# Moving the second half of the neighbourhood-attention gate columns from filler products into the paired Winograd projection jobs, with the retention fill counts adjusted

A Trainium2 kernel in Tile, reviewed for correctness before it was run.

## The reference

~~~python
import math
import jax, jax.numpy as jnp
from jax import lax
import numpy as np
D_MODEL = 1024
BATCH = 1
SEQ = 1024
DEPTH = 1
RET_HEADS = 4
RET_QK_DIM = 128
RET_V_DIM = 256
RET_CHUNK = 128
RET_QK_W = RET_HEADS * RET_QK_DIM
RET_V_W = RET_HEADS * RET_V_DIM
NA_HEADS = 8
NA_HEAD_DIM = 64
NA_W = NA_HEADS * NA_HEAD_DIM
GRID_W = 64
NA_WIN_ROWS = 8
NA_WIN_COLS = 16
NA_Q_BLOCK_COLS = 16
NA_K_BLOCK_COLS = 32
NA_REL_ROWS = 2 * NA_WIN_ROWS - 1
NA_REL_COLS = 2 * NA_WIN_COLS - 1
D_FF = 2816
RMS_EPS = 1e-6
ROPE_BASE = 10000.0
NEG_INF = -1e30
MIX_SPLITS = (RET_QK_W, RET_QK_W, RET_V_W, RET_V_W, NA_W, NA_W, NA_W, D_MODEL, D_MODEL)
MIX_IN_W = sum(MIX_SPLITS)
kernel_name = "hybrid_retention_natten_macaron_block"
def _rms_norm(x, gain):
    xf = x.astype(jnp.float32)
    y = xf * lax.rsqrt(jnp.mean(xf * xf, axis=-1, keepdims=True) + RMS_EPS)
    return (y * gain.astype(jnp.float32)).astype(x.dtype)
def _swiglu(x, w_in, w_out):
    g, u = jnp.split(x @ w_in, 2, axis=-1)
    return (jax.nn.silu(g) * u) @ w_out
def _rotary(x, pos):
    half = x.shape[-1] // 2
    inv = 1.0 / (ROPE_BASE ** jnp.linspace(0.0, 1.0, half, dtype=jnp.float32))
    ang = pos[:, None] * inv[None, :]
    cos, sin = jnp.cos(ang), jnp.sin(ang)
    x1, x2 = x[..., :half], x[..., half:]
    return jnp.concatenate([x1 * cos - x2 * sin, x1 * sin + x2 * cos], axis=-1)
def _retention_one_dir(q, k, v, log_gamma, strict):
    B, H, S, DK = q.shape
    DV = v.shape[-1]
    C = RET_CHUNK
    N = S // C
    qc = q.reshape(B, H, N, C, DK)
    kc = k.reshape(B, H, N, C, DK)
    vc = v.reshape(B, H, N, C, DV)
    idx = jnp.arange(C, dtype=jnp.float32)
    diff = idx[:, None] - idx[None, :]
    lower = (diff > 0) if strict else (diff >= 0)
    intra = jnp.where(lower[None], jnp.exp(log_gamma[:, None, None] * jnp.where(lower, diff, 0.0)[None]), 0.0)
    scores = jnp.einsum('bhnqd,bhnkd->bhnqk', qc, kc) * intra[None, :, None]
    inner = jnp.einsum('bhnqk,bhnkv->bhnqv', scores, vc)
    k_dec = jnp.exp(log_gamma[:, None] * (C - 1 - idx)[None, :])
    upd = jnp.einsum('bhnkd,bhnkv->nbhdv', kc * k_dec[None, :, None, :, None], vc)
    chunk_dec = jnp.exp(log_gamma * C)[None, :, None, None]
    def step(state, u):
        return chunk_dec * state + u, state
    _, prev = lax.scan(step, jnp.zeros((B, H, DK, DV), jnp.float32), upd)
    q_dec = jnp.exp(log_gamma[:, None] * (idx + 1.0)[None, :])
    cross = jnp.einsum('bhnqd,nbhdv->bhnqv', qc * q_dec[None, :, None, :, None], prev)
    return (inner + cross).reshape(B, H, S, DV)
def _bidirectional_retention(q, k, v, decay_fwd_logit, decay_bwd_logit):
    lg_f = jax.nn.log_sigmoid(decay_fwd_logit.astype(jnp.float32))
    lg_b = jax.nn.log_sigmoid(decay_bwd_logit.astype(jnp.float32))
    y_f = _retention_one_dir(q, k, v, lg_f, strict=False)
    flip = lambda a: jnp.flip(a, axis=2)
    y_b = flip(_retention_one_dir(flip(q), flip(k), flip(v), lg_b, strict=True))
    return y_f + y_b
def _neighborhood_attention(q, k, v, rel_bias):
    B, S, NH, DH = q.shape
    rows = S // GRID_W
    kr = min(NA_WIN_ROWS, rows)
    ncb = GRID_W // NA_Q_BLOCK_COLS
    qg = (q * (DH ** -0.5)).reshape(B, rows, GRID_W, NH, DH)
    kg = k.reshape(B, rows, GRID_W, NH, DH)
    vg = v.reshape(B, rows, GRID_W, NH, DH)
    c0 = jnp.arange(ncb, dtype=jnp.int32) * NA_Q_BLOCK_COLS
    q_cols = c0[:, None] + jnp.arange(NA_Q_BLOCK_COLS, dtype=jnp.int32)[None, :]
    key_cols = (jnp.clip(c0 - NA_WIN_COLS // 2, 0, GRID_W - NA_K_BLOCK_COLS)[:, None]
                + jnp.arange(NA_K_BLOCK_COLS, dtype=jnp.int32)[None, :])
    win_start = jnp.clip(q_cols - NA_WIN_COLS // 2, 0, GRID_W - NA_WIN_COLS)
    kcb = key_cols[:, None, :]
    col_mask = (kcb >= win_start[:, :, None]) & (kcb < win_start[:, :, None] + NA_WIN_COLS)
    col_idx = jnp.clip(kcb - q_cols[:, :, None] + NA_WIN_COLS - 1, 0, NA_REL_COLS - 1)
    def row_block(r):
        rs = jnp.clip(r - kr // 2, 0, rows - kr)
        q_r = lax.dynamic_index_in_dim(qg, r, axis=1, keepdims=False).reshape(B, ncb, NA_Q_BLOCK_COLS, NH, DH)
        k_blk = lax.dynamic_slice_in_dim(kg, rs, kr, axis=1)[:, :, key_cols]
        v_blk = lax.dynamic_slice_in_dim(vg, rs, kr, axis=1)[:, :, key_cols]
        s = jnp.einsum('bnqhd,brnkhd->bhnqrk', q_r, k_blk).astype(jnp.float32)
        row_idx = rs + jnp.arange(kr, dtype=jnp.int32) - r + NA_WIN_ROWS - 1
        bias = rel_bias[:, row_idx[None, None, :, None], col_idx[:, :, None, :]].astype(jnp.float32)
        s = jnp.where(col_mask[:, :, None, :], s + bias, NEG_INF)
        p = jax.nn.softmax(s.reshape(B, NH, ncb, NA_Q_BLOCK_COLS, kr * NA_K_BLOCK_COLS), axis=-1)
        p = p.reshape(s.shape).astype(v.dtype)
        o = jnp.einsum('bhnqrk,brnkhd->bnqhd', p, v_blk)
        return o.reshape(B, GRID_W, NH, DH)
    out = lax.map(row_block, jnp.arange(rows, dtype=jnp.int32))
    return out.transpose(1, 0, 2, 3, 4).reshape(B, S, NH * DH)
def _token_mixing(u, w_in, decay_fwd, decay_bwd, rel_bias, w_ret_out, w_na_out, w_out, pos):
    B, S, _ = u.shape
    points = [sum(MIX_SPLITS[:i + 1]) for i in range(len(MIX_SPLITS) - 1)]
    rq, rk, rv, rg, nq, nk, nv, g_ret, g_na = jnp.split(u @ w_in, points, axis=-1)
    heads = lambda a, d: a.reshape(B, S, RET_HEADS, d).transpose(0, 2, 1, 3).astype(jnp.float32)
    q = _rotary(heads(rq, RET_QK_DIM), pos)
    k = _rotary(heads(rk, RET_QK_DIM), pos) * (RET_QK_DIM ** -0.5)
    y = _bidirectional_retention(q, k, heads(rv, RET_V_DIM), decay_fwd, decay_bwd)
    y = y * lax.rsqrt(jnp.mean(y * y, axis=-1, keepdims=True) + RMS_EPS)
    y = y.transpose(0, 2, 1, 3).reshape(B, S, RET_V_W).astype(u.dtype)
    y_ret = (jax.nn.silu(rg) * y) @ w_ret_out
    na_heads = lambda a: a.reshape(B, S, NA_HEADS, NA_HEAD_DIM)
    y_na = _neighborhood_attention(na_heads(nq), na_heads(nk), na_heads(nv), rel_bias) @ w_na_out
    merged = jax.nn.sigmoid(g_ret) * y_ret + jax.nn.sigmoid(g_na) * y_na
    return merged @ w_out
def setup_inputs(seed: int = 0) -> dict:
    key = jax.random.key(seed)
    ks = jax.random.split(key, 20)
    f32 = jnp.float32
    def w(k, shape, fan_in):
        return jax.random.normal(k, (DEPTH,) + shape, f32) * (fan_in ** -0.5)
    def gain(k):
        return 1.0 + 0.05 * jax.random.normal(k, (DEPTH, D_MODEL), f32)
    gamma0 = 1.0 - 2.0 ** (-5.0 - np.arange(RET_HEADS, dtype=np.float32))
    logit0 = jnp.asarray(np.log(gamma0 / (1.0 - gamma0)), f32)
    return {
        "x": jax.random.normal(ks[0], (BATCH, SEQ, D_MODEL), f32),
        "ffn1_pre_norm": gain(ks[1]),
        "ffn1_w_in": w(ks[2], (D_MODEL, 2 * D_FF), D_MODEL),
        "ffn1_w_out": w(ks[3], (D_FF, D_MODEL), D_FF),
        "ffn1_post_norm": gain(ks[4]),
        "mix_pre_norm": gain(ks[5]),
        "w_mix_in": w(ks[6], (D_MODEL, MIX_IN_W), D_MODEL),
        "ret_decay_fwd": logit0[None] + 0.1 * jax.random.normal(ks[7], (DEPTH, RET_HEADS), f32),
        "ret_decay_bwd": logit0[None] + 0.1 * jax.random.normal(ks[8], (DEPTH, RET_HEADS), f32),
        "na_rel_bias": 0.02 * jax.random.normal(ks[9], (DEPTH, NA_HEADS, NA_REL_ROWS, NA_REL_COLS), f32),
        "w_ret_out": w(ks[10], (RET_V_W, D_MODEL), RET_V_W),
        "w_na_out": w(ks[11], (NA_W, D_MODEL), NA_W),
        "w_mix_out": w(ks[12], (D_MODEL, D_MODEL), D_MODEL),
        "mix_post_norm": gain(ks[13]),
        "ffn2_pre_norm": gain(ks[14]),
        "ffn2_w_in": w(ks[15], (D_MODEL, 2 * D_FF), D_MODEL),
        "ffn2_w_out": w(ks[16], (D_FF, D_MODEL), D_FF),
        "ffn2_post_norm": gain(ks[17]),
    }
def reference(x, ffn1_pre_norm, ffn1_w_in, ffn1_w_out, ffn1_post_norm, mix_pre_norm, w_mix_in,
              ret_decay_fwd, ret_decay_bwd, na_rel_bias, w_ret_out, w_na_out, w_mix_out, mix_post_norm,
              ffn2_pre_norm, ffn2_w_in, ffn2_w_out, ffn2_post_norm):
    S = x.shape[1]
    pos = jnp.arange(S, dtype=jnp.float32)
    for l in range(DEPTH):
        h = _swiglu(_rms_norm(x, ffn1_pre_norm[l]), ffn1_w_in[l], ffn1_w_out[l])
        x = x + 0.5 * _rms_norm(h, ffn1_post_norm[l])
        m = _token_mixing(_rms_norm(x, mix_pre_norm[l]), w_mix_in[l], ret_decay_fwd[l], ret_decay_bwd[l],
                          na_rel_bias[l], w_ret_out[l], w_na_out[l], w_mix_out[l], pos)
        x = x + _rms_norm(m, mix_post_norm[l])
        h = _swiglu(_rms_norm(x, ffn2_pre_norm[l]), ffn2_w_in[l], ffn2_w_out[l])
        x = x + 0.5 * _rms_norm(h, ffn2_post_norm[l])
    return x
_drawn_inputs = setup_inputs
def setup_inputs(seed=0):
    import zlib
    import numpy as np
    out = dict(_drawn_inputs(seed))
    spreads = {}
    factors = {'na_rel_bias': 8.0, 'ffn2_post_norm': 3.635}
    for name, (base, spread) in spreads.items():
        noise = np.random.default_rng([zlib.crc32(name.encode()), seed]).standard_normal(out[name].shape)
        drawn = base * np.exp(spread * noise) if base else spread * noise
        out[name] = __import__('jax').numpy.asarray(drawn.astype(out[name].dtype))
    for name, factor in factors.items():
        out[name] = (out[name] * factor).astype(out[name].dtype)
    return out
~~~

## The kernel before

This version passed the check below.

Parts that the change does not touch are left out, as marked.

~~~python
import itertools
from contextlib import ExitStack, nullcontext
import numpy as np
import concourse.bass as bass
import concourse.tile as tile
from concourse import mybir
from concourse.masks import make_identity
from concourse._compat import with_exitstack
F32 = mybir.dt.float32
F32R = mybir.dt.float32r
AF = mybir.ActivationFunctionType
ALU = mybir.AluOpType
AX = mybir.AxisListType
PSUM = bass.MemoryType.PSUM
DRAM = bass.MemoryType.DRAM
P = 128
D = 1024
S = 1024
KT = D // P
TT = S // P
DFF = 2816
FT = DFF // P
EPS = 1e-6
RH = 4
NHP = 4
NA_FILL = (12, 2, 2)
RET_FILL = (14, 2, 2, 4, 2, 3, 0, 1, 2)
FLIP_FILL = (12, 12, 12, 12, 2)
LOADS = (6, 9, 12, 15, 18, 22, 28, 33, 38)
NA_UNITS = ((0, 0, 0), (3, 1, 0), (1, 0, 1), (1, 0, 2), (4, 1, 1), (4, 1, 2), (2, 0, 3), (5, 1, 3))
KEY_OFF = (0, 8, 24, 32)
LOW = (26, 31, 36, 41, 46, 51)
RET_SCALE = 128 ** -0.5
class Core:
    def __init__(self, tc, const, wpool, psum, dram):
        self.tc, self.nc = tc, tc.nc
        self.const, self.wpool, self.psum, self.dram = const, wpool, psum, dram
        nc = self.nc
        self.ident = const.tile([P, P], F32, name="ident")
        make_identity(nc, self.ident)
        self.mhalf = const.tile([P, 8], F32, name="mhalf")
        nc.gpsimd.memset(self.mhalf, -0.5)
        self.small = None
    def split(self, h, l, src, scale=None, eng=None):
        nc = self.nc
        hf = h.bitcast(F32)
        if scale is None:
            self.done = [nc.scalar.copy(h, src).ins,
                         (eng or nc.vector).tensor_tensor(l, src, hf, ALU.subtract).ins]
        else:
            self.done = [nc.scalar.activation(h, src, AF.Copy, scale=scale).ins,
                         nc.vector.scalar_tensor_tensor(l, src, scale, hf, op0=ALU.mult, op1=ALU.subtract).ins]
    def store(self, dst, src):
        self.nc.gpsimd.dma_start(dst, src)
    def raw(self, src, n=D):
        raw = self.wpool.tile([P, D], F32, tag="wraw", name="wraw", bufs=4)
        self.fetch = self.nc.sync.dma_start(raw[:, :n], src).ins
        return raw
    def after(self, e, names):
        for n in names:
            self.tc.add_manual_dep(e, n, mybir.DependencyInfo(
                mybir.DependencyClass.NoSync, mybir.DependencyReason.DATA), reason="order")
    def piece(self, src, eng=None):
        h = self.wpool.tile([P, 512], F32R, tag="wh", name="wh", bufs=8)
        l = self.wpool.tile([P, 512], F32R, tag="wl", name="wl", bufs=8)
        self.split(h, l, src, eng=eng)
        return h, l
    def load_w(self, src):
        raw = self.raw(src)
        return [self.piece(raw[:, b * 512:(b + 1) * 512]) for b in range(2)]
    def mm3(self, ps, a, b, start, stop, again=False):
        mm = self.nc.tensor.matmul
        mm(ps, a[0], b[0], start=start, stop=False, skip_group_check=again)
        mm(ps, a[0], b[1], start=False, stop=False, skip_group_check=again)
        self.tail = mm(ps, a[1], b[0], start=False, stop=stop, skip_group_check=again).ins.name
    def bank(self, tag="ps", bufs=6):
        return self.psum.tile([P, 512], F32, tag=tag, name=tag, bufs=bufs)
    def rstd(self, ms, n):
        r = self.small.tile([P, 8], F32, tag="rstd", name="rstd", bufs=4)
        self.nc.gpsimd.tensor_tensor(r[:, :n], ms, self.mhalf[:, :n], ALU.pow)
        return r
    def norm_T(self, x, gain, t, pool, put, ss=None):
        nc = self.nc
        xn = pool.tile([P, D], F32, tag="tmp", name="tmp", bufs=3)
        if ss is None:
            ss = self.small.tile([P, 3], F32, tag="ss3", name="ss3", bufs=6)
            for b in range(2):
                bs = slice(b * 512, (b + 1) * 512)
                nc.scalar.activation(xn[:, bs], x[:, bs], AF.Square, scale=1.0 / 32.0, accum_out=ss[:, b:b + 1])
        with self.tc.high_priority(offset=100):
            nc.vector.tensor_scalar(ss[:, 2:3], ss[:, 0:1], ss[:, 1:2], EPS, ALU.add, ALU.add)
            r = self.rstd(ss[:, 2:3], 1)
        for b in range(2):
            bs = slice(b * 512, (b + 1) * 512)
            nc.vector.scalar_tensor_tensor(xn[:, bs], x[:, bs], r[:, 0:1], gain[:, bs], op0=ALU.mult, op1=ALU.mult)
        return lambda: self.flip([xn[:, :512], xn[:, 512:]], t, put)
    def flip(self, halves, t, put, tag="pt", bufs=2):
        for g, h in enumerate(halves):
            pt = self.bank(tag, bufs)
            for j in range(4):
                self.nc.tensor.transpose(pt[:, j * P:(j + 1) * P], h[:, j * P:(j + 1) * P], self.ident)
            f = put(t, g, pt.rearrange("p (k t) -> p k t", k=4))
        return f
    def proj_T(self, w, xop, nk, bank, h):
        for k in range(nk):
            ks = slice((k % 4) * P, (k % 4 + 1) * P)
            self.mm3(bank, [p[:, ks] for p in w[k // 4]], xop(k, h), k == 0, k == nk - 1)
    def out_proj(self, nk, lhs, wload, done, orders, groups=((0, 1, 2), (3, 4, 5), (6, 7)), tail=3, lags={}, lag=8,
                 space=3):
        left = []
        def one(t, k, a, w):
            for e in [e for e in left if e[0] <= 0]:
                left.remove(e)
                f = e[1]()
                if f is not None:
                    left.append([2, f])
            for b in range(2):
                self.mm3(banks[t][b], a[t], w[b], k == order[0], k == order[-1])
            for e in left:
                e[0] -= 1
# ... lines 121 to 154 left out
class Ep:
    def __init__(self, c, pool, post, pre, half, resid, dst, put):
        self.c, self.pool, self.half, self.resid, self.dst, self.put = c, pool, half, resid, dst, put
        nc = c.nc
        self.post = pool.tile([P, D], F32, tag="gpost", name="gpost", bufs=1)
        nc.sync.dma_start(self.post, post)
        self.pre = None
        if pre is not None:
            self.pre = pool.tile([P, D], F32, tag="gpre", name="gpre", bufs=1)
            nc.sync.dma_start(self.pre, pre)
    def __call__(self, t, banks):
        c, nc = self.c, self.c.nc
        y = self.pool.tile([P, D], F32, tag="tmp", name="tmp", bufs=3)
        x = self.pool.tile([P, D], F32, tag="epx", name="epx", bufs=2)
        nc.sync.dma_start(x, self.resid(t))
        ss = c.small.tile([P, 3], F32, tag="ss3", name="ss3", bufs=6)
# ... lines 171 to 176 left out
        sx = c.small.tile([P, 3], F32, tag="ss3", name="ss3", bufs=6)
# ... lines 178 to 187 left out
class Winograd:
    NAMES = ("a11", "a12", "a22", "s1", "s2", "s3", "s4")
# ... lines 190 to 196 left out
    def op(self, n):
        if n not in self.ops:
            self.ops[n] = [self.pools[n].tile([P, 4, 512], F32R, tag="x", name=f"{n}{q}",
# ... lines 200 to 203 left out
    def add(self, pool, order):
        for n in order:
            self.ops[n] = [pool.tile([P, 4, 512], F32R, name=f"{n}{q}") for q in "hl"]
    def put(self, t, g, pt):
# ... lines 208 to 212 left out
        def tmp():
            return self.tmp.tile([P, 4, P], F32, tag="cmb", name="cmb", bufs=4)
# ... lines 215 to 235 left out
def first_factors(c, wx, fin, far, pool, gpool, sums, spare, small, x, xt, gain, ahead):
# ... lines 237 to 239 left out
    def wide(n):
        return (pool.tile([P, S], F32, tag="gt", name="gt", bufs=3) if n else
                gpool.tile([P, 2, 512], F32, tag="g", name="g", bufs=1).rearrange("p q t -> p (q t)"))
    places = {}
    for k in range(4):
        places[0, k] = pool.tile([P, 512], F32, tag=f"c{k % 2}", name=f"c{k % 2}", bufs=2)
        places[0, k + 4] = pool.tile([P, 512], F32, tag="gth", name="gth", bufs=4)
# ... lines 247 to 255 left out
    def squares(h):
        for t in range(4):
            r = ([n() for n in ((sums, sums), (spare, spare))[t % 2]] if h == 0 else [wide((0, 3, 1, 2)[t])])
            n = S // len(r)
            for b, a in enumerate(r):
                nc.sync.dma_start(a, x[(4 * h + t) * P:(4 * h + t + 1) * P, b * n:(b + 1) * n])
            yield
            for b, a in enumerate(r):
                nc.scalar.activation(a, a, AF.Square, scale=1.0 / 32.0, accum_out=ss[:, h + b, t:t + 1] if h == 0 else ss[:, 2, t:t + 1])
# ... lines 265 to 281 left out
    def wfetch(i, b):
        if b == 0:
            raws[i] = c.wpool.tile([P, D], F32, tag="wraw", name="wraw", bufs=4)
# ... lines 285 to 302 left out
    U = ("s4", "a22")
# ... lines 304 to 340 left out
    for h, i in enumerate(more):
# ... lines 342 to 346 left out
        put(i)
    yield
    for _ in rows[1]:
        pass
# ... lines 351 to 354 left out
    for k in range(4):
# ... lines 356 to 362 left out
        c.split(*part("s2", k), s2[k])
        yield
    for k in range(4):
        a21, a22 = block(1, k), block(1, k + 4)
# ... lines 367 to 378 left out
class Pairs:
# ... lines 380 to 403 left out
    def leads(self, far={}, tile=None):
        for i in (*far, *range(self.held)):
            g = self.c.raw(self.srcs[i][0])
            self.begun[i] = []
            for j, a in enumerate(("a11", "a12")):
# ... lines 409 to 412 left out
                for k in range(4):
                    self.c.mm3(bank, [p[:, k * P:(k + 1) * P] for p in b], (ah[:, k], al[:, k]), k == 0, k == 3)
                    yield
                if i in far:
                    e = tile()
# ... lines 418 to 421 left out
    def lead(self, save=None, between=(), on_pool=(), abreast=1, extra=0, early=False, far={}):
# ... lines 423 to 431 left out
        while tiles:
# ... lines 433 to 448 left out
            for i, *pair in zip(group, *ps):
# ... lines 450 to 455 left out
                if i in far:
                    for a, b in zip(far[i], pair):
                        e = self.c.wpool.tile([P, 512], F32, tag="t2", name="t2", bufs=2)
# ... lines 459 to 462 left out
    def behind(self, e):
        if self.last is not None:
            self.c.tc.add_manual_dep(e.ins, self.last.name, mybir.DependencyInfo(
                mybir.DependencyClass.NoSync, mybir.DependencyReason.DATA), reason="order")
    def blocks(self, i):
        g = self.fetched.pop(i) if i in self.fetched else self.c.raw(self.srcs[i][0])
        return g, self.c.raw(self.srcs[i][1]), self.c.wpool.tile([P, 512], F32, tag="t2", name="t2", bufs=2)
# ... lines 470 to 530 left out
def ffn_in(c, pairs, pool, put, ahead=0):
# ... lines 532 to 534 left out
    for i in range(FT):
        gate = [pool.tile([P, 512], F32, tag=f"c{j}", name=f"c{j}", bufs=2) for j in range(2)]
        gt = pool.tile([P, S], F32, tag="gt", name="gt", bufs=3)
        up = gt[:, :512], gt[:, 512:]
        def done(j, src=None):
            if j < 2:
                nc.scalar.activation(gate[j], gate[j] if src is None else src, AF.Silu)
            if j in (1, 2):
                last[:] = [pairs.end, nc.vector.tensor_tensor(up[j % 2], gate[j % 2], up[j % 2], ALU.mult).ins]
        with c.tc.high_priority(offset=ahead) if ahead and i == 0 else nullcontext():
            pairs.run(i, (*gate, *up).__getitem__, done)
        put(i, gt)
    put.drain()
    return last + put.traced
class LeftFactors:
# ... lines 550 to 552 left out
    def __call__(self, i, gt):
# ... lines 554 to 560 left out
        if i % 2 == 0:
            self.a11, self.a21 = gt[:, 512:], gt[:, :512]
            self.s = [self.tmp.tile([P, 4, P], F32, tag="cmb", name="cmb", bufs=4)
# ... lines 564 to 571 left out
    def split(self, n, j, a):
        c = self.c
        h, l = self.parts.tile([P, 512], F32, tag="gth", name="gth", bufs=4), a.bitcast(F32R)
# ... lines 575 to 584 left out
class Blocks:
    def __init__(self, c, pools):
        self.c, self.pools, self.n = c, pools, 0
    def __call__(self, src):
        p = self.pools[self.n % len(self.pools)]
        self.n += 1
        a = p.tile([P, 2, 512], F32, tag="g", name="g", bufs=self.pools.count(p))
        self.c.nc.sync.dma_start(a.rearrange("p q t -> p (q t)"), src)
        return [a[:, q].bitcast(F32R) for q in range(2)]
class Epilogue:
    def __init__(self, c, pool, post, pre, resid, dst, put):
        self.c, self.resid, self.dst, self.put = c, resid, dst, put
        self.src = post, pre
        self.post, self.pre = (None if g is None else pool.tile([P, D], F32, name=f"gain{i}")
                               for i, g in enumerate(self.src))
        self.ss = [[c.small.tile([P, 3], F32, tag="ss4", name="ss4", bufs=2 * TT) for _ in range(2)]
# ... lines 601 to 609 left out
    def steps(self, t, x, halves, ready=False):
# ... lines 611 to 616 left out
        r = c.rstd(ss[:, 2:3], 1)
        yield
        for b, h in enumerate(halves):
            bs = slice(b * 512, (b + 1) * 512)
            nc.vector.scalar_tensor_tensor(x[:, bs], h, r[:, 0:1], x[:, bs], op0=ALU.mult, op1=ALU.add)
            nc.sync.dma_start(self.dst(t)[:, bs], x[:, bs])
            if self.pre is not None:
                nc.scalar.activation(h, x[:, bs], AF.Square, scale=1.0 / 32.0, accum_out=sx[:, b:b + 1])
        yield
        if self.pre is None:
            return
        nc.vector.tensor_scalar(sx[:, 2:3], sx[:, 0:1], sx[:, 1:2], EPS, ALU.add, ALU.add)
        r = c.rstd(sx[:, 2:3], 1)
        for b, h in enumerate(halves):
            bs = slice(b * 512, (b + 1) * 512)
            nc.vector.scalar_tensor_tensor(h, x[:, bs], r[:, 0:1], self.pre[:, bs], op0=ALU.mult, op1=ALU.mult)
        yield lambda *a: c.flip(halves, t, self.put, *a)
def ffn_out(c, tiles, q, blocks, w_out, gl, ep, tail, side={}):
    nc = c.nc
    NK = FT // 2
# ... lines 637 to 650 left out
    def sub(out, a, b):
        e = nc.gpsimd.tensor_tensor(out, a, b, ALU.subtract).ins
        if order:
            c.tc.add_manual_dep(e, order[-1].name, mybir.DependencyInfo(
# ... lines 655 to 741 left out
    with c.tc.high_priority(offset=80):
        for n in range(3):
            load(0, 0, n)
            operand(n)
            for e in tail:
                for f in c.done:
                    if e.engine == f.engine:
                        c.tc.add_manual_dep(e, f.name, mybir.DependencyInfo(
# ... lines 750 to 782 left out
def stream(c, pools, src):
    n0 = itertools.count()
    def lhs(k, toks):
# ... lines 786 to 788 left out
        h, l = (pools[last].tile([P, 512], F32, tag="g", name="g", bufs=2 if last else 6) for _ in range(2))
# ... lines 790 to 794 left out
def na_cores(c, pool, d, bias, fill, n0, n1, n2, first, early):
    nc = c.nc
    kop, qraw, qop, vop, ots, bts = {}, {}, {}, {}, {}, {}
    def qload(hp):
        qraw[hp] = [pool.tile([P, S], F32, tag="qraw", name="qraw", bufs=2) for _ in range(2)]
# ... lines 800 to 803 left out
    def qsplit(hp, cb):
        qop[hp, cb] = []
        for e in range(2):
            q = [pool.tile([P, 16, 16], F32R, tag=f"q{e}{p}", name=f"q{p}", bufs=2) for p in "hl"]
            c.split(*q, qraw[hp][e].rearrange("p (r c) -> p r c", c=64)[:, :, 16 * cb:16 * cb + 16], scale=0.125)
            qop[hp, cb].append([p.rearrange("p r c -> p (r c)") for p in q])
    def load(hp):
        kr = pool.tile([P, S], F32, tag="kraw", name="kraw", bufs=1)
        first.append(nc.sync.dma_start(kr, d["nk"][hp]).ins.name)
        kop[hp] = [pool.tile([P, S], F32R, tag=f"k{e}", name=f"k{e}", bufs=2) for e in range(2)]
# ... lines 814 to 818 left out
    def vload(hp, cb):
        vr = pool.tile([P, 4, P], F32, tag="vraw", name="vraw", bufs=1)
        v = pool.tile([P, 8, 2, 64], F32R, tag="v", name="v", bufs=2)
# ... lines 822 to 824 left out
    def scores(hp, var, rg, cb):
        if (hp, var) not in bts:
            bts[hp, var] = pool.tile([P, 2, 384], F32, tag="bt", name="bt", bufs=2)
            nc.sync.dma_start(bts[hp, var], bias[hp, var])
        bt = bts[hp, var]
        s = pool.tile([P, 2, 384], F32, tag="s", name="s", bufs=2)
        st = c.small.tile([P, 6], F32, tag="nast", name="nast", bufs=4)
# ... lines 832 to 843 left out
        rc = c.small.tile([P, 2], F32, tag="narc", name="narc", bufs=4)
# ... lines 845 to 848 left out
    def flip(s):
        pts = pool.tile([P, 6, 2, P], F32R, tag="pts", name="pts", bufs=2)
# ... lines 851 to 857 left out
    def values(hp, rg, cb, pt):
        if hp not in ots:
            ots[hp] = pool.tile([P, 2, 16, 64], F32, tag="ot", name="ot", bufs=2)
# ... lines 861 to 875 left out
    pool.tile([P, 6, 2, P], F32R, tag="pts", name="pts", bufs=2)
    pool.tile([P, 8, 2, 64], F32R, tag="v", name="v", bufs=2)
    pool.tile([P, 4, P], F32, tag="vraw", name="vraw", bufs=1)
    pool.tile([P, 512], F32, name="pad")
    qload(0)
    load(0)
    ots[0] = pool.tile([P, 2, 16, 64], F32, tag="ot", name="ot", bufs=2)
# ... lines 883 to 912 left out
class Decays:
# ... lines 914 to 916 left out
    def make(self, c, pool, logits, tabs, behind):
        nc = c.nc
        t = pool.tile([P, 8, 6], F32, name="dect")
        x = pool.tile([P, 8], F32, name="decx")
# ... lines 921 to 936 left out
        tb = pool.tile([P, 4], F32, name="dectb")
        nc.sync.dma_start(tb, tabs[:, 256:260])
        df = pool.tile([P, 2, P], F32, name="decd")
# ... lines 940 to 962 left out
def ret_cores(c, pool, spool, d, dec, fill, n, early):
    nc = c.nc
    NC = TT
    def load(h):
        raw = {}
        for q in "kq":
            raw[q] = pool.tile([P, S], F32, tag=f"{q}raw", name=f"{q}raw", bufs=1)
            nc.sync.dma_start(raw[q], d[f"r{q}"][h])
        return raw
    def split_qk(raw, behind):
        ops = {q: [pool.tile([P, S], F32R, tag=f"{q}{p}", name=f"{q}{p}", bufs=1) for p in "hl"] for q in "kq"}
# ... lines 974 to 980 left out
    def vchunks(h):
        kept = {}
        def get(cc):
            c0 = cc // 2 * 2
            if c0 not in kept:
                vh, vl = (pool.tile([P, 2, 256], F32, tag=f"v{q}", name=f"v{q}", bufs=4) for q in "hl")
# ... lines 987 to 991 left out
    def kdec(h, k):
        kd = [[pool.tile([P, NC, P], F32R, tag=f"kd{q}{b}", name=f"kd{q}{b}", bufs=1) for q in "hl"] for b in range(2)]
# ... lines 994 to 1009 left out
    def state(st, b):
        s = [pool.tile([P, 256], F32R, tag=f"s{b}{q}", name=f"s{b}{q}", bufs=2) for q in "hl"]
        c.split(*s, st)
        return s
    def scores(h, ops, cc):
# ... lines 1015 to 1017 left out
        a = pool.tile([P, P], F32, tag="a", name="a", bufs=2)
        ap = [pool.tile([P, P], F32R, tag=f"a{q}", name=f"a{q}", bufs=2) for q in "hl"]
# ... lines 1020 to 1022 left out
    def norm(h, cc, cross, inner):
        y = pool.tile([P, 256], F32, tag="y", name="y", bufs=2)
        yn = pool.tile([P, 256], F32, tag="yn", name="yn", bufs=3)
# ... lines 1026 to 1032 left out
        ss = c.small.tile([P, 2], F32, tag="ss", name="ss", bufs=4)
# ... lines 1034 to 1038 left out
    def store(h, cc, yn):
        cs = slice(cc * P, (cc + 1) * P)
        rg = spool.tile([P, 2, P], F32, tag="rg", name="rg", bufs=5)
# ... lines 1042 to 1056 left out
    for h in range(RH):
        kf, kb = kd
        sb = pool.tile([P, NC, 256], F32, tag="sb", name="sb", bufs=1)
# ... lines 1060 to 1076 left out
        for cc in range(NC):
# ... lines 1078 to 1084 left out
            if cc < NC - 1:
                old, st = st, pool.tile([P, 256], F32, tag="st", name="st", bufs=2)
# ... lines 1087 to 1108 left out
def trunk_layer(ctx: ExitStack, tc, x, xt, g1a, w1i, w1o, g1b, gma, wmt, wnv, wrv, logits, dtab, rope, bias,
                wro, wno, wmo, gmb, g2a, w2i, w2o, g2b, out):
    nc = tc.nc
    const = ctx.enter_context(tc.tile_pool(name="const", bufs=1))
    wpool = ctx.enter_context(tc.tile_pool(name="w", bufs=1))
    psum = ctx.enter_context(tc.tile_pool(name="psum", bufs=1, space=PSUM))
    dram = ctx.enter_context(tc.tile_pool(name="dram", bufs=1, space=DRAM))
    edge = ctx.enter_context(tc.tile_pool(name="edge", bufs=1, side="right"))
    c = Core(tc, const, wpool, psum, dram)
    c.small = const
    pad = edge.tile([P, 32], F32, name="edge")
    def dt(name, shape):
        return dram.tile(shape, F32, name=name)
    gl = [{n: dram.tile([FT // 2, P, 1024], F32, name=f"g{i}{n}") for n in Winograd.NAMES} for i in range(2)]
    x1, x2 = dt("x1", [S, D]), dt("x2", [S, D])
    d = {
# ... lines 1125 to 1127 left out
        "rv": dt("rv", [TT, P, D]), "rg": dt("rg", [8, P, S]), "ry": dt("ry", [8, P, S]),
        "dec": dt("dec", [P, 536]), "far": dt("far", [3, 2, P, 512]), "far1": dt("far1", [6, 2, P, 512]), "far2": dt("far2", [3, 2, P, 512]), "sr": dt("sr", [8, P, S]), "sn": dt("sn", [8, P, S]), "z": dt("z", [8, P, S]), "m": dt("m", [8, 2, P, S]),
    }
    def rows(a):
        return lambda t: a[t * P:(t + 1) * P, :]
    right, left = ExitStack(), ExitStack()
    def pool(stack, name, side="left"):
        return stack.enter_context(tc.tile_pool(name=name, bufs=1, side=side, reuse_waits="tile"))
    apool = pool(right, "a1", "right")
    early = pool(right, "early", "right")
    wx = Winograd(c, apool, early, None, order=("s4", "a22", "s3", "a12", "s1", "s2", "a11"))
    g0 = pool(left, "gl10")
    with tc.tile_pool(name="fin1", bufs=1, reuse_waits="tile") as fp:
        def lead():
            return early.tile([P, 512], F32, tag="lead", name="lead", bufs=6)
        def sums():
            return early.tile([P, 4, P], F32, tag="cmb", name="cmb", bufs=4).rearrange("p k t -> p (k t)")
        fin = Pairs(c, wx, [(w1i[i], w1i[FT + i]) for i in LeftFactors.order], 3, 3)
        far = {i: d["far1"][n] for n, i in enumerate((8, 10, 12, 14, 16, 18))}
        steps = first_factors(c, wx, fin, far, fp, g0, sums, lead, pad, x, xt, g1a, (3, 4, 5, 8, 10))
        next(steps)
        fin.lead(lead, [lambda: next(steps)] * 4, (12,), 1, 1, far=far)
        for _ in steps:
            pass
        tail = ffn_in(c, fin, fp, LeftFactors(c, early, fp, gl[0]), 40)
    right.close()
    spool = pool(left, "s1")
    x0pool = pool(right, "x0", "right")
    x1_stack = ExitStack()
    x1pool = pool(x1_stack, "x1", "right")
    wx = Winograd(c, (x0pool, x1pool, spool), None, (4, 4, 2, 8, 8, 8, 8), d["a21"])
    ep_stack, g_stack = ExitStack(), ExitStack()
    ep = pool(ep_stack, "ep1")
    g1 = pool(g_stack, "gl11")
    b11, b12, b21, b22 = ([p.tile([P, 4, 512], F32, tag="x", name="x", bufs=n) for p, n in q] for q in (
        ((x0pool, 4),) * 3, ((x1pool, 2), (x1pool, 2), (x0pool, 4)), ((spool, 8),) * 3, ((spool, 8),) * 3))
    q = [p.tile([P, 4, 512], F32, tag="x", name="q", bufs=n) for p, n in ((ep, 2), (ep, 2), (spool, 8), (spool, 8))]
    ahead = {}
    lows = {}
    def low_split(j):
        lows[j] = c.load_w(wrv[(j + 2) // 4][(j + 2) % 4])
    def low_store(j):
        for b, (_, l) in enumerate(lows.pop(j)):
            nc.sync.dma_start(d["wrvl"][(j + 2) // 4, (j + 2) % 4][:, b * 512:(b + 1) * 512], l.bitcast(F32))
    fo = Epilogue(c, ep, g1b, gma, rows(x), rows(x1), wx.put)
    rest = ffn_out(c, [[b11, b12], [b21, b22]], q, Blocks(c, (g0, *[g1] * 6)), w1o, gl[0], fo, tail,
                   {**{n + m: (lambda j=j, f=f: f(j)) for j, n in enumerate(LOW) for m, f in ((0, low_split), (2, low_store))},
                    **{n: (lambda j=j: ahead.update({j: c.load_w(wnv[j])})) for j, n in enumerate((65, 66))}})
    g_stack.close()
    wx.tmp = pool(g_stack, "cmb1")
    a21 = []
    def xh(t, k):
        return a21 if (t, k) == (1, 0) else wx.op(("a11", "a12", None, "a22")[2 * t + k])
    qk = []
    def kept(src, low):
        raw = c.raw(src)
        w, c.fetched = [], [c.fetch]
        for b in range(2):
            bs = slice(b * 512, (b + 1) * 512)
            h, l = (c.wpool.tile([P, 512], F32R, tag=f"w{q}", name=f"w{q}", bufs=8) for q in "hl")
            nc.scalar.copy(h, raw[:, bs])
            c.fetched.append(nc.sync.dma_start(l.bitcast(F32), low[:, bs]).ins)
            w.append((h, l))
        return w
    def vproj(src, groups, done, lead=1, low=None):
        w = []
        for toks in groups:
            banks = {t: c.bank() for t in toks}
            for k in range(KT):
                while len(w) < min(KT, k + lead):
                    n = len(w) // 2
                    w += ahead.pop(n) if n in ahead else c.load_w(src[n]) if low is None or n < low[0] else kept(src[n], low[1][n])
                    if n > 1 and qk:
                        for e in c.fetched:
                            c.after(e, qk)
                        qk.clear()
                for t in toks:
                    tt = slice((t % 4) * P, (t % 4 + 1) * P)
                    c.mm3(banks[t], [q[:, k % 4, tt] for q in xh(t // 4, k // 4)], w[k], k == 0, k == KT - 1)
                    yield
            for t in toks:
                done(t, banks[t])
    evpool = []
    def ev():
        return evpool[0].tile([P, S], F32, tag="ev", name="ev", bufs=3)
    def half_ev():
        return evpool[0].tile([P, 512], F32, tag="ev", name="ev", bufs=6 if len(evpool) == 1 else 4)
    def done_nv(t, b):
        e = half_ev()
        nc.scalar.copy(e, b)
        c.store(d["nv"][2 * t:2 * t + 2].rearrange("r c d -> (r c) d"), e)
    def done_rv(j):
        def f(t, b):
            e = ev()
            nc.scalar.copy(e[:, :512], b)
            c.store(d["rv"][t][:, j * 512:(j + 1) * 512], e[:, :512])
        return f
    jobs = [(16 + i, 20 + i, d["nq"][i], d["nk"][i], None) for i in range(NHP)]
    for i in range(RH):
        jobs += [(i, 4 + i, d["rq"][i], d["rk"][i], "rotary"),
                 (8 + 2 * i, 9 + 2 * i, d["rg"][2 * i], d["rg"][2 * i + 1], AF.Silu)]
    jobs += [(32 + 2 * i, 33 + 2 * i, d["sn"][2 * i], d["sn"][2 * i + 1], AF.Sigmoid) for i in range(2)]
    mx = Pairs(c, wx, [(wmt[j[0]], wmt[j[1]]) for j in jobs], 3, joined=False)
    def first():
        yield from vproj(wnv, ((0, 1, 2, 3),), done_nv)
        yield from mx.leads({i: d["far"][n] for n, i in enumerate((3, 12, 13))}, half_ev)
    fill = Filler(first())
    evpool[:] = [wx.tmp, None]
    for f, k in zip(rest, FLIP_FILL):
        fill(k)
        f = f()
        if f is not None:
            fill(FLIP_FILL[4])
            f()
    g_stack.close()
    ep_stack.close()
    with tc.tile_pool(name="pa", bufs=1, reuse_waits="tile") as pa:
        evpool[:] = [pa]
        fill.drain()
        swaps = []
        def half():
            return pa.tile([P, 512], F32, tag="ev", name="ev", bufs=6)
        tabs = [[pa.tile([P, 512], F32, tag="tab", name="tab", bufs=4) for _ in range(2)] for _ in range(2)]
        for h in range(2):
            for j in range(2):
                nc.sync.dma_start(tabs[h][j], rope[:, j, h * 512:(h + 1) * 512])
        for i, (_, _, f, g, fn) in enumerate(jobs):
            parts = {}
            def part(j):
                parts[j] = half()
                return parts[j]
            def done(j):
                h = j % 2
                dst = (f, g)[j // 2][:, h * 512:(h + 1) * 512]
                while swaps:
                    swaps.pop()()
                if fn == "rotary":
                    swaps.append(rotate(c, pa.tile([P, 512], F32, tag="evt", name="evt", bufs=4), parts[j], *tabs[h], dst, [] if j == 0 else [mx.ahead]))
                    return
                if fn is not None:
                    nc.scalar.activation(parts[j], parts[j], fn)
                c.store(dst, parts[j])
            mx.run(i, part, done, i not in (NHP - 1, len(jobs) - 1))
            if i == 2:
                x1pool = pool(x1_stack, "x1b", "right")
                a21[:] = [x1pool.tile([P, 4, 512], F32R, name=f"a21{q}") for q in "hl"]
                for k in range(2):
                    raw = c.raw(d["a21"][:, 2 * k:2 * k + 2].rearrange("p k t -> p (k t)"))
                    c.split(*[q[:, 2 * k:2 * k + 2].rearrange("p k t -> p (k t)") for q in a21], raw)
            if i == NHP - 1:
                dec = pa.tile([P, 536], F32, name="dec")
                Decays(dec).make(c, pa, logits, dtab, [mx.end.name])
                c.store(d["dec"], dec)
                for _ in vproj(wnv, ((4, 5, 6, 7),), done_nv):
                    pass
            if i == NHP:
                for cb in range(4):
                    c.after(nc.scalar.dma_start(d["nvg"][cb].rearrange("t (r c) d -> (t r) c d", r=4),
                                                d["nv"][:, KEY_OFF[cb]:KEY_OFF[cb] + 32, :]).ins, [mx.end.name])
    left.close()
    m_stack, o_stack = ExitStack(), ExitStack()
    mix = pool(m_stack, "mix")
    evpool[:] = [mix]
    def gate(i, dst, halves=(0, 1)):
        w = c.load_w(wmt[i])
        e = ev()
        for h in halves:
            hs = slice(h * 512, (h + 1) * 512)
            b = c.bank()
            for k in range(KT):
                ks = slice((k % 4) * P, (k % 4 + 1) * P)
                c.mm3(b, [p[:, ks] for p in w[k // 4]], [q[:, k % 4] for q in xh(h, k // 4)], k == 0, k == KT - 1)
                yield
            nc.scalar.activation(e[:, hs], b, AF.Sigmoid)
        hs = slice(halves[0] * 512, halves[-1] * 512 + 512)
        c.store(dst[:, hs], e[:, hs])
    def products():
        for j in range(2):
            yield from vproj(wrv[j], ((0, 1, 2), (3, 4, 5), (6, 7)), done_rv(j), 3, (2 * (1 - j), d["wrvl"][j]))
        yield "rv"
        for i in range(4, 8):
            yield from gate(32 + i, d["sn"][i])
        for i in range(NHP):
            nc.gpsimd.dma_start(d["no"][i, 0], d["no"][i, 1], accum_op=ALU.add, max_dma_last_dim=1024)
        for i in range(4):
            yield from gate(24 + i, d["sr"][i])
        for i in range(4, 8):
            yield from gate(24 + i, d["sr"][i], (1,))
        x1_stack.close()
        opool = pool(o_stack, "o", "right")
        oop = [opool.tile([P, 4, S], F32R, name=f"o{q}") for q in "hl"]
        for i in range(4, 8):
            raw = c.raw(d["no"][i - 4, 0])
            c.split(oop[0][:, i - 4], oop[1][:, i - 4], raw)
            yield from gate(24 + i, d["sr"][i], (0,))
        for i in range(8):
            if i % 2 == 0:
                w = c.load_w(wno[i // 2])
            e = ev()
            nc.sync.dma_start(e, d["sn"][i])
            for h in range(2):
                hs = slice(h * 512, (h + 1) * 512)
                b = c.bank()
                for k in range(4):
                    c.mm3(b, [p[:, k * P:(k + 1) * P] for p in w[i % 2]], [q[:, k, hs] for q in oop], k == 0, k == 3)
                    yield
                nc.vector.tensor_tensor(e[:, hs], b, e[:, hs], ALU.mult)
            c.store(d["z"][i], e)
    fill = Filler(products())
    with tc.tile_pool(name="na", bufs=1, reuse_waits="tile") as na:
        early = []
        na_cores(c, na, d, bias, fill, *NA_FILL, qk, early)
    late = pool(m_stack, "late")
    late.tile([P, 104], F32, name="pad")
    tabs = late.tile([P, 536], F32, name="dec")
    c.after(nc.sync.dma_start(tabs, d["dec"]).ins, early)
    dec = Decays(tabs)
    fill.until("rv")
    with tc.tile_pool(name="ret", bufs=1, reuse_waits="tile") as ret:
        ret_cores(c, ret, late, d, dec, fill, RET_FILL, early)
    y_stack = ExitStack()
    ypool = pool(y_stack, "y")
    yop = [[ypool.tile([P, 4, S], F32R, tag="xy", name="xy", bufs=4) for _ in range(2)] for _ in range(2)]
    wr = {i: c.load_w(wro[i]) for i in range(3)}
    fill.drain()
    o_stack.close()
    right.close()
    g_stack = ExitStack()
    gs = pool(g_stack, "gs2", "right")
    ro = pool(y_stack, "ro")
    for k in range(KT):
        raw = c.raw(d["ry"][k])
        c.split(yop[0][k // 4][:, k % 4], yop[1][k // 4][:, k % 4], raw)
    for i0 in (0, 3, 6):
        tiles = range(i0, min(i0 + 3, 8))
        m, z, w, banks = {}, {}, {}, {}
        for i in tiles:
            w[i] = wr.pop(i) if i in wr else c.load_w(wro[i])
            banks[i] = [c.bank() for _ in range(2)]
            for q, name, src in ((m, "m", "sr"), (z, "z", "z")):
                q[i] = ro.tile([P, S], F32, tag=name, name=name, bufs=4)
                nc.sync.dma_start(q[i], d[src][i])
        def one(i, k):
            ks = slice((k % 4) * P, (k % 4 + 1) * P)
            for h in range(2):
                c.mm3(banks[i][h], [p[:, ks] for p in w[i][k // 4]], xslice(yop)(k, h), k == 0, k == KT - 1)
        for k in range(KT if i0 == 0 else 0):
            for i in tiles:
                one(i, k)
        for i in tiles:
            for k in range(KT if i0 > 0 else 0):
                one(i, k)
            for h in range(2):
                hs = slice(h * 512, (h + 1) * 512)
                nc.vector.tensor_tensor(m[i][:, hs], banks[i][h], m[i][:, hs], ALU.mult)
                nc.vector.tensor_tensor(m[i][:, hs], m[i][:, hs], z[i][:, hs], ALU.add)
            c.split(z[i].bitcast(F32R), m[i].bitcast(F32R), m[i])
            for q, a in enumerate((z[i], m[i])):
                c.store(d["m"][i][q], a)
    y_stack.close()
    m_stack.close()
    a_stack, wm_stack = ExitStack(), ExitStack()
    apool = pool(a_stack, "a2", "right")
    wm = pool(wm_stack, "wm", "right")
    cmb, gx = pool(left, "cmb2"), pool(left, "gx")
    wx = Winograd(c, apool, cmb, None, order=("s1", "s3", "a12", "s2", "a11"))
    held = {}
    def wload(g, k):
        if k not in held:
            raw = c.raw(wmo[k])
            held[k] = []
            for b in range(2):
                src = raw[:, b * 512:(b + 1) * 512]
                if k < 4:
                    held[k].append(c.piece(src))
                    continue
                held[k].append([wm.tile([P, 512], F32R, name=f"wm{q}{k}{b}") for q in "hl"])
# ... lines 1405 to 1409 left out
    with tc.tile_pool(name="ep2", bufs=1, reuse_waits="tile") as ep:
# ... lines 1411 to 1414 left out
        def save():
            return gs.tile([P, 512], F32, tag="g", name="g", bufs=6)
# ... lines 1417 to 1420 left out
    with tc.tile_pool(name="fin2", bufs=1, reuse_waits="tile") as fp:
# ... lines 1422 to 1426 left out
    w = [w2.tile([P, 4, 512], F32, name=f"w{i}") for i in range(12)]
    tiles = [[[w[n] for n in m] for m in q] for q in (((11, 10, 9), (8, 7, 6)), ((2, 1, 0), (5, 4, 3)))]
    with tc.tile_pool(name="out2", bufs=1, reuse_waits="tile") as op:
        q = [op.tile([P, 4, 512], F32, tag="q", name="q", bufs=4) for _ in range(4)]
# ... lines 1431 to 1464 left out
def kernel(**inputs):
    import concourse.bacc as _bacc
    from concourse.bass_utils import run_bass_kernel_spmd as _run
    a = {n: np.asarray(v)[0] for n, v in inputs.items()}
    def gain(n):
# ... lines 1470 to 1487 left out
    for i, v in enumerate(arrays):
        v = np.ascontiguousarray(v)
        feeds[f"in_{i}_dram"] = v
        args.append(nc.dram_tensor(f"in_{i}_dram", v.shape, mybir.dt.from_np(v.dtype), kind="ExternalInput").ap())
    args.append(nc.dram_tensor("out_0_dram", (S, D), F32, kind="ExternalOutput").ap())
# ... lines 1493 to 1497 left out
~~~

## The change

The sigmoid gate for the neighbourhood branch has eight 128-column blocks. Four were already computed as Winograd pairs and four as plain eight-step products used to fill TensorE during retention. The change computes all eight as Winograd pairs, which need fewer matmuls per block. It drops the plain products from the filler and lowers two retention fill counts so that the remaining filler still spreads over the retention phase.

~~~diff
--- before.py
+++ after.py
@@ -23,9 +23,9 @@
 EPS = 1e-6
 RH = 4
 NHP = 4
 NA_FILL = (12, 2, 2)
-RET_FILL = (14, 2, 2, 4, 2, 3, 0, 1, 2)
+RET_FILL = (14, 2, 1, 4, 2, 2, 0, 1, 2)
 FLIP_FILL = (12, 12, 12, 12, 2)
 LOADS = (6, 9, 12, 15, 18, 22, 28, 33, 38)
 NA_UNITS = ((0, 0, 0), (3, 1, 0), (1, 0, 1), (1, 0, 2), (4, 1, 1), (4, 1, 2), (2, 0, 3), (5, 1, 3))
 KEY_OFF = (0, 8, 24, 32)
@@ -1225,9 +1225,9 @@
     jobs = [(16 + i, 20 + i, d["nq"][i], d["nk"][i], None) for i in range(NHP)]
     for i in range(RH):
         jobs += [(i, 4 + i, d["rq"][i], d["rk"][i], "rotary"),
                  (8 + 2 * i, 9 + 2 * i, d["rg"][2 * i], d["rg"][2 * i + 1], AF.Silu)]
-    jobs += [(32 + 2 * i, 33 + 2 * i, d["sn"][2 * i], d["sn"][2 * i + 1], AF.Sigmoid) for i in range(2)]
+    jobs += [(32 + 2 * i, 33 + 2 * i, d["sn"][2 * i], d["sn"][2 * i + 1], AF.Sigmoid) for i in range(4)]
     mx = Pairs(c, wx, [(wmt[j[0]], wmt[j[1]]) for j in jobs], 3, joined=False)
     def first():
         yield from vproj(wnv, ((0, 1, 2, 3),), done_nv)
         yield from mx.leads({i: d["far"][n] for n, i in enumerate((3, 12, 13))}, half_ev)
@@ -1304,10 +1304,8 @@
     def products():
         for j in range(2):
             yield from vproj(wrv[j], ((0, 1, 2), (3, 4, 5), (6, 7)), done_rv(j), 3, (2 * (1 - j), d["wrvl"][j]))
         yield "rv"
-        for i in range(4, 8):
-            yield from gate(32 + i, d["sn"][i])
         for i in range(NHP):
             nc.gpsimd.dma_start(d["no"][i, 0], d["no"][i, 1], accum_op=ALU.add, max_dma_last_dim=1024)
         for i in range(4):
             yield from gate(24 + i, d["sr"][i])
~~~

## The check

The check is the build for the chip, then a run in the instruction-level simulator with its race detector on. The run must end, and the outputs must be finite and agree with the reference within bounds. The ways it can end:

A. it passes
B. a data race: two accesses to the same memory (SBUF, PSUM or DRAM) that nothing orders, a PSUM bank conflict among them
C. a semaphore race: a wait that different increments can meet, or an increment or clear that is not ordered with a wait and can change what the wait sees
D. deadlock or hang: instructions wait on each other for ever, whether the build finds the cycle, the simulator stops, or the run times out
E. NaN or inf turns up in an output or on the way
F. wrong values: finite, but they differ from the reference by more than the check allows
G. a read of memory that was never written or still holds another tile's data, or an access out of bounds
H. the build refuses the kernel: no space, an operand or instruction that the hardware rules do not allow, or a check of the builder such as low-precision accumulation
I. the chip stops the program with an error

## The review, before the run

**Coverage of the gate blocks.** The old filler ran `gate(32 + i, d["sn"][i])` for i = 4..7, so weight blocks 36..39 went to `sn[4..7]`. The new jobs at i = 2, 3 are `(36, 37, sn[4], sn[5])` and `(38, 39, sn[6], sn[7])`. Every block is written exactly once. The function is still `AF.Sigmoid`, applied in `done` before `c.store(dst, parts[j])`. The destination expression `(f, g)[j // 2][:, h * 512:(h + 1) * 512]` covers both halves of both blocks.

**Reader of `sn`.** The only reader shown is `nc.sync.dma_start(e, d["sn"][i])` in the last loop of `products`. It is traced well after the `pa` phase, and `sn` is a DRAM tile, so Tile orders the load behind the store.

**Pair indices.** `jobs` grows from 14 to 16 entries. The far leads stay keyed on 3, 12 and 13, which are still valid and still the same pairs, and `d["far"]` still has three entries. The end test uses `len(jobs) - 1`, so job 15 now suppresses the look-ahead and job 13 does not. The new transition is 13 to 14, a far job followed by an ordinary one. `mx` did not have it with look-ahead before, because job 3 is excluded by `NHP - 1`. The first FFN has far jobs 8, 10, 12, 14, 16, 18 with ordinary jobs between them, so the class supports that sequence, although there with the default `joined` and without look-ahead. Ordinary to ordinary already occurs in jobs 4..11.

**Lifetimes of x operands.** All 16 jobs run inside `pa`. `left.close()`, which drops the Winograd sums in `spool`, comes after it. The removed gates used both halves and ran before `x1_stack.close()`. The `sr` gates 4..7 still run half 1 before the close and half 0 after it, from `a11` and `a12`.

**SBUF space.** No new tag or larger tile appears. The `ev` halves keep `bufs=6` and are reused job by job. `opool` takes 2 × 16 KiB per partition, in the same place in the sequence relative to `x1_stack.close()`.

**Filler counts.** After `"rv"` the old generator had 64 (sn) + 64 + 32 units before the x1 close, then 32 + 64, for 256 in total. The new one has 96 before the close and 96 after, for 192. If both reduced entries are used once per chunk, 2 × 4 heads × 8 chunks removes 64 retention fill units, which matches. Any miscount only shifts work into `fill.drain()`.

**PSUM and weight slots.** After `"rv"` the filler holds one `ps` bank at a time, both before and after the change. No interleaving therefore needs more of the six banks than before. `wr` takes six of the eight `wh` slots before the drain and the current filler step holds two. That fits, and the next load waits only for earlier matmuls.

**Least trusted place.** The accumulating DMA `nc.gpsimd.dma_start(d["no"][i, 0], d["no"][i, 1], accum_op=ALU.add, ...)` now follows `yield "rv"` directly. Earlier, 64 gate units stood between them. If filler calls inside `na_cores` ran past the mark, this add would be traced before the last head pair stored `no`, and Tile would preserve that wrong order. The rv phase is 2 × 8 × (3+3+2) = 128 units. `NA_FILL` is (12, 2, 2) over 32 units. If both 2s are called on every unit and the 12 once, the total is 140, which passes the mark.

The loop body and `Filler` are not shown. `fill.until("rv")` after `na_cores` implies that the mark is normally still ahead at that point. Also, an `until` that simply scanned on for a mark already passed would have emptied the filler before retention, making the tuned `RET_FILL` pointless. When the mark is still ahead, the add is traced after every `no` store and is ordered by DRAM tile tracking.

**Numerics.** Four more blocks go through the split fp32r Winograd path that already produces `sn[0..3]`. The extra rounding is small and passes through a sigmoid.

Chances: A 0.70, B 0.03, C 0.01, D 0.05, E 0.04, F 0.07, G 0.05, H 0.04, I 0.01.

Forecast: A.

## The result

The version produced NaN or inf.

~~~text
NonfiniteError: no_98 has 131072 nan elements, 100%
~~~

## Why

**What the message names.** `no_98 has 131072 nan elements, 100%` is a full block of 128 × 1024 values. That is the size of one `[P, S]` slot such as `d["no"][i, 0]` or `d["no"][i, 1]`. The simulator fills memory that was never written with NaN, so a slot that is NaN in every element is most likely one that nothing had stored to yet.

**The lines.** The accumulating copy `nc.gpsimd.dma_start(d["no"][i, 0], d["no"][i, 1], accum_op=ALU.add, max_dma_last_dim=1024)` sits inside the generator `products()`. `na_cores` is handed that generator through `fill, *NA_FILL`, and, though the stores are not printed, it is also the code that should store `no`. Nothing shown ties the adds to those stores except how far the generator has been advanced. Tile orders DRAM accesses as traced, so an add traced before a store is executed before it.

**The arithmetic.**
- The two `vproj` passes yield 2 × 8 × (3+3+2) = 128 times, and the mark `yield "rv"` is item 129.
- Before the change, four `gate(32 + i, ...)` calls followed, 16 yields each, so 64. The adds then ran on advance 194.
- After the change, the adds run on advance 130, and all four run in that one advance.
- `NA_FILL` is (12, 2, 2). With 8 units for each of 4 head pairs, and both 2s spent on every unit, `na_cores` advances the filler 12 + 32 × 4 = 140 times.
- 140 is below 194 but above 130.

On that count, advance 130 falls in the 30th of the 32 units. If head pairs are the outer loop, that is inside the last pair, before its output can have been stored in full. The add then reads an unwritten `no` slot.

Neither the rv count nor `NA_FILL` changed. If the adds run early now, the previous version also passed the mark inside `na_cores`. The 64 gate units hid this by acting as the distance between mark and adds.

**What has nothing to do with it.** `RET_FILL` is passed to `ret_cores`, which is traced after `na_cores` returns. The two added jobs write `sn[4..7]`, while the attention inputs `nq` and `nk` come from jobs 0 to 3 and are unchanged. Only the removal of the gate loop moves the adds.

**Repair (not run).** The smallest is to move the `for i in range(NHP):` loop with the adds below `for i in range(4): yield from gate(24 + i, d["sr"][i])`. Those gates also yield 4 × 16 = 64 times, so the adds are back on advance 194. The read `c.raw(d["no"][i - 4, 0])` still comes after them.

That cures this case but leaves the order resting on counts. A sturdier form (not run) takes the adds out of `products()` and traces them in `trunk_layer` straight after `na_cores`, before `ret_cores`. That relies on `na_cores` having issued all its `no` stores by the time it returns.

**Not settled.** `Filler`, the loop of `na_cores` and the `no` stores are left out, so 140, the 30th unit and the last head pair are a count under a stated assumption. The message does not say whether the source or the destination slot of the add was NaN. How `until("rv")` treats a mark already passed is not shown either.

## On a chip

The add would take whatever HBM held, and a plain store of that head pair traced afterwards would overwrite the slot, so slot 0 would silently lack slot 1's values. This rests on the code's trace order and on the Trainium skill's "DMA: Bandwidth & Descriptors" page, which says an accumulating DMA reads its destination and writes it later; the stores of `no`, and what unwritten HBM would hold on a chip, are not shown.

## The review in hindsight

The review found the place and did the right sum: "the total is 140, which passes the mark." It then let that go with "`fill.until("rv")` after `na_cores` implies that the mark is normally still ahead at that point." That inference set aside the review's own count. An `until` call is just as consistent with a safety net that does nothing once the mark has gone by. The second argument, that a passed mark would have emptied the filler, assumes one particular `until`.

The printed code allowed a check that needs no more of the hidden code than the 140 already assumed. Working out the old margin as well gives adds on advance 194 before and 130 after, with 140 between them. An estimate that clears the old threshold and fails the new one fits a passing version before the change, so the earlier pass was no evidence for safety now. The review noted "Earlier, 64 gate units stood between them" but did not draw this comparison.

It gave 0.70 to passing and 0.04 to E, although the step it distrusted led straight to a read of an unwritten `no`. It also said of the fill counts that "Any miscount only shifts work into `fill.drain()`", which holds for `RET_FILL`, spent after `na_cores` has returned, but does not carry over to `NA_FILL`, whose advances decide where the adds are traced.

## What to carry to other kernels

When work is removed from a generator that fills gaps in another phase, list every step in it that reads what that phase writes, and recount the advance on which each now runs. Compare the old and new positions with the number of advances the phase can make, because removed units may have been the only thing keeping a consumer behind its producer. Tile orders accesses as they are traced, so it keeps a read that was traced too early ahead of the write it needed.
